# A change to a kernel

A Trainium2 kernel in raw Bass. Each change is traced through the code before it is run; then its result is given, and at the end why.

## The inputs

From the reference program:

~~~python
D_MODEL = 1024
BATCH = 1
SEQ = 512
DEPTH = 1
DEC_BATCH = 1
DEC_SEQ = 32
PAST_LEN = 512
CHUNK = 64
N_HEADS = 16
Q_LORA = 256
KV_LORA = 128
NOPE_DIM = 64
ROPE_DIM = 32
V_DIM = 64
QK_DIM = NOPE_DIM + ROPE_DIM
ROPE_THETA = 10000.0
Q_BLOCK = 128
LRU_WIDTH = D_MODEL
LRU_BLOCKS = 8
LRU_BLOCK_W = LRU_WIDTH // LRU_BLOCKS
LRU_CONV_W = 4
RG_C = 8.0
D_FF = 2816
FFN_CONV_W = 3
EPS = 1e-6
N_IN = Q_LORA + KV_LORA + ROPE_DIM + LRU_WIDTH + 2 * D_MODEL
IN_SPLITS = (Q_LORA,
             Q_LORA + KV_LORA,
             Q_LORA + KV_LORA + ROPE_DIM,
             Q_LORA + KV_LORA + ROPE_DIM + LRU_WIDTH,
             Q_LORA + KV_LORA + ROPE_DIM + LRU_WIDTH + D_MODEL)
kernel_name = 'hybrid_mla_rglru_convffn_stream_step'
~~~

The reference program's inputs, by name, type and shape:

~~~text
x_prompt: float32 [1, 512, 1024]
x_sample: float32 [1, 32, 1024]
cache_kv_latent: float32 [1, 1, 512, 128]
cache_k_rope: float32 [1, 1, 512, 32]
state_lru_h: float32 [1, 1, 1024]
state_lru_conv: float32 [1, 1, 3, 1024]
state_ffn_conv: float32 [1, 1, 2, 5632]
g_mix_norm: float32 [1, 1024]
w_in: float32 [1, 1024, 3488]
g_q_a: float32 [1, 256]
w_q_b: float32 [1, 256, 1536]
g_kv_a: float32 [1, 128]
w_kv_b: float32 [1, 128, 2048]
g_qn: float32 [1, 64]
g_qr: float32 [1, 32]
g_kn: float32 [1, 64]
g_kr: float32 [1, 32]
lru_conv_w: float32 [1, 4, 1024]
lru_conv_b: float32 [1, 1024]
w_rg: float32 [1, 8, 128, 128]
b_rg: float32 [1, 1024]
w_ig: float32 [1, 8, 128, 128]
b_ig: float32 [1, 1024]
lru_lambda: float32 [1, 1024]
w_out: float32 [1, 1024, 1024]
g_ffn_norm: float32 [1, 1024]
w_up: float32 [1, 1024, 5632]
ffn_conv_w: float32 [1, 3, 5632]
ffn_conv_b: float32 [1, 5632]
w_down: float32 [1, 2816, 1024]
~~~

## The kernel

This version passes the check below. Parts that the changes do not touch are left out, as marked.

~~~python
import numpy as np
import concourse.bass as bass
from concourse import mybir
from concourse.alu_op_type import AluOpType as ALU
F32 = mybir.dt.float32
F32R = mybir.dt.float32r
I32 = mybir.dt.int32
ACT = mybir.ActivationFunctionType
X = mybir.AxisListType.X
P = 128
D = 1024
KD = D // P
SEQ, DEC, PAST = 512, 32, 512
CHUNK = 64
NH, NOPE, ROPE, VD = 16, 64, 32, 64
QK = NOPE + ROPE
HR = ROPE // 2
QL, KVL = 256, 128
# ... lines 19 to 30 left out
LEAD = 4
NK = SEQ + PAST + DEC
NKT = NK // P + 1
LASTP = P - DEC
NT = SEQ // P
TOK = [(i * P, 0, P) for i in range(NT)] + [(S0, LASTP, DEC)]
NTT = len(TOK)
# ... lines 38 to 43 left out
NF = len(FIRST)
COLUMNS = {"U": LAT, "A": LAT + D, "B": LAT + 2 * D}
I_LAT, I_IN = 0, 4
I_G = I_IN + NF
I_OUT = I_G + 12
# ... lines 49 to 54 left out
NP_ = NH // 2
# ... lines 56 to 64 left out
        self.sem, self.n, self.term = sem, 0, 0
# ... lines 66 to 85 left out
def layer(nc, i, c, o):
    from contextlib import ExitStack
    ctx = ExitStack()
    with ctx:
# ... lines 90 to 100 left out
        ident = fixed("ident", [P, P])
        ones = fixed("ones", [P, P])
        rope = fixed("rope", [P, NTT, 2, ROPE])
        bc = fixed("bc", [P, KVL + QK + ROPE])
# ... lines 105 to 116 left out
        U = fixed("U", [P, KD, LEAD + T])
# ... lines 118 to 141 left out
        V = fixed("V", [P, 2, NKT, 3, VD])
        p_at = place
        Pn = fixed("Pn", [P, 3, SEQ])
        PT = fixed("PT", [P, 2, SEQ])
# ... lines 146 to 195 left out
        PS = ctx.enter_context(nc.psum_tensor("PS", [P, 8, 512], F32))
# ... lines 197 to 214 left out
        def sem(name):
            return ctx.enter_context(nc.semaphore(name))
# ... lines 217 to 234 left out
        s_latp, s_nn, s_krr = sem("latent_products"), sem("latent_normed"), sem("key_rotated")
# ... lines 236 to 241 left out
        s_tra, s_gqr = sem("kq_columns_left"), sem("query_gain_scaled")
        s_gp, s_gf, s_gt = sem("gate_half_product"), sem("gate_half_evacuated"), sem("gate_tanh")
# ... lines 244 to 246 left out
        s_v, s_vf = sem("v_product"), sem("v_evacuated")
        s_kqs, s_kqm = sem("kq_squares"), sem("kq_mean")
        s_kn, s_qn, s_qr = sem("k_normed"), sem("q_normed"), sem("q_rotated")
        s_tr, s_trf = sem("kq_transposed"), sem("kq_columns")
# ... lines 251 to 256 stand in the diff
        s_gc, s_sg, s_h2, s_hh, s_hl = sem("gate_conv"), sem("gate_silu"), sem("hidden"), sem("hidden_hi"), sem("hidden_lo")
        s_yt, s_yn, s_ysample = sem("y_transposed"), sem("y_natural"), sem("last_sample_natural")
        block = ctx.enter_context(nc.Block())
        w_in_k = i["w_in"][0].rearrange("(k p) n -> p k n", p=P)
        w_out_k = i["w_out"][0].rearrange("(k p) n -> p k n", p=P)
        w_up_k = i["w_up"][0].rearrange("(k p) n -> p k n", p=P)
        w_down_k = i["w_down"][0].rearrange("(k p) n -> p k n", p=P)
        w_q_k = i["w_q_b"][0].rearrange("(k p) n -> p k n", p=P)
        raw3 = raw[:, :, :].rearrange("p s (k n) -> p s k n", k=KD)
        HP = PAST // 2
        R2 = 2 * DEC
# ... lines 268 to 273 stand in the diff
        def _(sp):
            sp.dma_start(ident[:, :], c["ident"]).then_inc(s_ident, 16)
            for t, (c0, p0, n) in enumerate(TOK):
                src = i["x_prompt"][0, c0:c0 + n, :] if t < NT else i["x_sample"][0]
                sp.dma_start(xnat[p0:, t, :], src).then_inc(s_xt[t], 16)
# ... lines 279 to 292 left out
            def w_in_item(t):
                kind, n = FIRST[t - I_IN] if t < I_G else gate_of(t)
                sp.wait_ge(s_lo, t - 3)
                c0 = COLUMNS[kind] + n * P
                sp.dma_start(raw3[:, t % 4], w_in_k[:, :, c0:c0 + P]).then_inc(s_w[t % 4], 16)
            def w_out_item(t):
                c0 = (t - I_OUT) * P
                sp.wait_ge(s_lo, t - 3)
                sp.dma_start(raw3[:, t % 4], w_out_k[:, :, c0:c0 + P]).then_inc(s_w[t % 4], 16)
# ... lines 302 to 325 left out
            for t in range(I_IN + 11, I_G + 5):
# ... lines 327 to 335 left out
            w_in_item(I_G + 5)
# ... lines 337 to 363 left out
            sp.dma_start(o[1][0][:, m * P:(m + 1) * P], ynat[0:DEC, m % 2, NT, :]).then_inc(s_ylast, 16)
# ... lines 365 to 370 left out
        def _(pool):
            step = Count(s_pool)
            pool.wait_ge(s_xt[NT], 16)
            pool.dma_start(bc[:, 0:KVL], i["g_kv_a"].broadcast_to([P, KVL])).then_inc(s_const, 16)
            pool.dma_start(bc[:, KVL + NOPE:KVL + QK], i["g_qr"].broadcast_to([P, ROPE])).then_inc(s_const, 16)
            pool.dma_start(bc[:, KVL + QK:], i["g_kr"].broadcast_to([P, ROPE])).then_inc(s_const, 16)
# ... lines 377 to 388 left out
            def store_latents():
                pool.wait_ge(s_const, 16 * 8)
                pool.wait_ge(s_nn, NTT)
# ... lines 392 to 396 left out
                nc.gpsimd.tensor_tensor(k2, krot[:, 2, :, :], krot[:, 3, :, :], ALU.add).then_inc(s_krr, 1)
                pool.wait_ge(s_krr, 2)
                for c0, n, dst_p, dst_s in ((QL, KVL, o[2], o[7]), (QL + KVL, ROPE, o[3], o[8])):
                    pool.dma_start(dst_p[0, 0].rearrange("(t p) n -> p t n", p=P), nat[:, 0:NT, c0:c0 + n]).then_inc(s_lout, 16)
                    pool.dma_start(dst_s[0, 0], nat[LASTP:P, NT, c0:c0 + n]).then_inc(s_lout, 16)
            store_latents()
            def scale_rotation():
                pool.wait_ge(s_krr, 2)
                pool.wait_ge(s_gqr, 1)
                for half in range(2):
                    g = bc[:, KVL + NOPE + half * HR:KVL + NOPE + (half + 1) * HR]
# ... lines 408 to 413 stand in the diff
                pool.wait_ge(s_qn, q + 1)
                for n in range(2):
                    by = rope[:, :, n, :].unsqueeze(2).to_broadcast([P, NTT, 2, ROPE])
                    step.on(nc.gpsimd.tensor_tensor(rot[:, n, :, :, :], qr, by, ALU.mult))
                pool.wait_ge(s_pool, step.value())
                nc.gpsimd.tensor_tensor(q1, rot[:, 0, :, :, 0:HR], rot[:, 1, :, :, HR:], ALU.subtract)
                nc.gpsimd.tensor_tensor(q2, rot[:, 1, :, :, 0:HR], rot[:, 0, :, :, HR:], ALU.add).then_inc(s_qr, 1)
            def mix(p):
# ... lines 422 to 427 left out
                nc.gpsimd.tensor_tensor(h_p, h_p, o_p, ALU.add).then_inc(s_mix, 1)
# ... lines 429 to 444 left out
            sample_starts(1)
            conv_tail(5)
            sample_starts(2)
            conv_tail(6)
# ... lines 449 to 454 stand in the diff
                if p + 1 < NP_:
                    rotate(p + 1)
                if p == 0:
                    sample_starts(6)
# ... lines 459 to 464 left out
            for m in range(KD):
# ... lines 466 to 468 left out
                nc.gpsimd.tensor_tensor(x2ss[:, :], x2ss[:, :], sq2[:, m % 2, :], ALU.add).then_inc(s_ss2, 1)
# ... lines 470 to 488 left out
            for m in range(KD - 2):
                pool.wait_ge(s_yn, 2 * m + 2)
                pool.dma_start(y_p[:, :, m * P:(m + 1) * P], ynat[:, m % 2, 0:NT, :]).then_inc(s_yout[m % 2], 16)
                pool.dma_start(o[1][0][:, m * P:(m + 1) * P], ynat[0:DEC, m % 2, NT, :]).then_inc(s_yout[m % 2], 16)
# ... lines 493 to 496 left out
        def _(act):
# ... lines 498 to 500 left out
            def split_hi(t, slot, loaded, n=KD * P):
# ... lines 502 to 504 left out
                nc.scalar.activation(hi[:, slot % 2, 0:n], raw[:, slot % 4, 0:n], ACT.Copy).then_inc(s_hi, 1)
            def output_split_hi(r):
                t = I_OUT + r
                act.wait_ge(s_w[t % 4], 16 * (t // 4 + 1))
                nc.scalar.activation(out_hi[r - 2][:, :], raw[:, t % 4, :], ACT.Copy).then_inc(s_hi, 1)
            def rsqrt_guess(dst, src, sem_):
                link(nc.scalar.activation(dst, src, ACT.Ln))
                nc.scalar.activation(dst, dst, ACT.Exp, scale=-0.5).then_inc(sem_, 1)
            def xT_left(t):
                c0, _, n = TOK[t]
                act.wait_ge(s_xTd, t + 1)
                nc.scalar.activation(xT[:, 0:4, c0:c0 + n], PS[:, 2 * (t % 2), :].rearrange("p (k n) -> p k n", k=4)[:, :, 0:n],
                                     ACT.Copy).then_inc(s_xTa, 1)
            def x_hi(dst, k, g0):
                nc.scalar.activation(dst[:, k, :], xT[:, k, :], ACT.Copy, scale=vec[:, g0 + k:g0 + k + 1]).then_inc(s_xh, 1)
# ... lines 520 to 522 left out
            nc.scalar.activation(vec[:, 0:V_ALL], PS[:, 6, 0:V_ALL], ACT.Copy).then_inc(s_vec, 1)
# ... lines 524 to 531 left out
            for t, (c0, p0, n) in enumerate(TOK):
# ... lines 533 to 540 left out
            for t in range(NTT):
# ... lines 542 to 545 left out
                nc.scalar.activation(nat[:, t, :], PS[:, 3 + t, 0:LAT], ACT.Copy, scale=small[:, 3, t:t + 1])
# ... lines 547 to 580 left out
            def lru_exps(first, end):
                for n in range(first, end):
# ... lines 583 to 585 left out
                    if n > first:
                        lru_square(n - 1, step.value() - 1)
                lru_square(end - 1, step.value())
            def latent_columns(t):
                c0, _, n = TOK[t]
                act.wait_ge(s_lt, t + 3)
                bank = PS[:, 4 + t, :]
                for a in range(NQ):
                    nc.scalar.activation(cqT[:, a, c0:c0 + n], bank[:, a * P:a * P + n], ACT.Copy, scale=vec[:, V_GQA + a:V_GQA + a + 1])
                nc.scalar.activation(latT[:, c0:c0 + n], bank[:, 2 * P:2 * P + n], ACT.Copy)
                nc.scalar.activation(KT[NOPE:QK, 0, c0:c0 + n], bank[NOPE:QK, 3 * P:3 * P + n], ACT.Copy).then_inc(s_lta, 1)
            def last_states():
# ... lines 598 to 600 left out
                nc.scalar.activation(st[:, 0:2, blocks].rearrange("p a n -> p n a"), ends, ACT.Copy).then_inc(s_ends, 1)
            def lru_mults(first, end):
                for n in range(first, end):
# ... lines 604 to 611 left out
            def evacuate_kq(q, u, bank):
# ... lines 613 to 618 left out
                if u < 3:
                    dst = Kn[q % 2][:, 4 * u:4 * u + tiles, :, :].rearrange("p t h n -> p (t h n)")
                    nc.scalar.activation(dst, PS[:, bank, 0:tiles * P], ACT.Copy).then_inc(s_kqf, 1)
                else:
                    t0 = 2 * (u - 3)
                    dst = Qn[q % 2][:, t0:t0 + tiles, :, :].rearrange("p t h n -> p (t h n)")
                    nc.scalar.activation(dst, PS[:, bank, 0:tiles * 2 * QK], ACT.Copy).then_inc(s_kqf, 1)
# ... lines 626 to 639 left out
            def evacuate_v(q, u, bank):
                if u == 0 and q >= 2:
                    act.wait_ge(s_pv, q * 9 - 9)
                act.wait_ge(s_v, q * 3 + (u + 1))
                tiles, p0 = (4, 0) if u < 2 else (1, LASTP)
                dst = V[p0:, q % 2, 4 * u:4 * u + tiles, 0:3:2, :]
                nc.scalar.activation(dst, PS[p0:, bank, 0:tiles * P].rearrange("p (t h n) -> p t h n", h=2, n=VD), ACT.Copy).then_inc(s_vf, 1)
            def value_ones(s):
# ... lines 648 to 652 left out
                full = NKT - 1
                nc.scalar.activation(V[:, s, 0:full, 1, :], ones[:, 0:VD].unsqueeze(1).to_broadcast([P, full, VD]), ACT.Copy)
                nc.scalar.activation(V[LASTP:, s, full, 1, :], ones[LASTP:, 0:VD], ACT.Copy)
                nc.scalar.activation(V[0:LASTP, s, full, :, :].rearrange("p h n -> p (h n)"), zero[0:LASTP, 0:1].to_broadcast([LASTP, 3 * VD]),
                                     ACT.Copy).then_inc(s_clear, 1)
            def exps(p, n):
# ... lines 659 to 665 left out
                else:
                    nc.scalar.activation(Pn[:, 2, 0:HP], bank[:, 0:HP], ACT.Exp, bias=sm[:, 2:3])
                    nc.scalar.activation(Pn[0:R2, 2, HP:HP + DEC], bank[0:R2, HP:HP + DEC], ACT.Exp, bias=sm[0:R2, 2:3]).then_inc(s_e, 1)
            def probs_columns(p, n):
                act.wait_ge(s_pt, p * 9 + (n + 1))
                if p or n >= 2:
                    act.wait_ge(s_pv, p * 9 + n - 1)
                b = (n + p) % 2
                w = width(n) if n < 8 else 2 * P + R2
                nc.scalar.activation(PT[:, b, 0:w], PS[:, 6 + b, 0:w], ACT.Copy).then_inc(s_ptf, 1)
            def head_sums(p, h):
                act.wait_ge(s_pv, 9 * p + 4 * (h + 1))
# ... lines 678 to 683 stand in the diff
                    act.wait_ge(s_used, I_OUT)
                nc.scalar.activation(mxh[:, m, :], U[:, m, LEAD:], ACT.Copy, scale=0.5).then_inc(s_mh, 1)
            def columns_left(q, v, bank):
                par, bank = q % 2, PS[:, bank, :]
                act.wait_ge(s_tr, q * 5 + (v + 1))
                if v < 2:
                    last = nc.scalar.activation(KT[0:NOPE, 2 * par + 1, v * 512:(v + 1) * 512], bank[NOPE:, :], ACT.Copy,
                                                scale=gkn[NOPE:, :])
                else:
                    if q == 0:
                        act.wait_ge(s_m2, KD)
                    last = nc.scalar.activation(QT[0:QK, 2 * par, 0:SEQ], bank[0:QK, :], ACT.Copy)
                last.then_inc(s_tra, 1)
            def attend(p):
                kq, following = p + 2 < NP_, p + 1 < NP_
                for n in range(9):
                    if n < 8:
                        exps(p, n + 1)
                    elif following:
                        exps(p + 1, 0)
                    probs_columns(p, n)
                    if kq and n < 3:
# ... lines 706 to 713 left out
                    if n == 1 and 1 <= p <= 5:
                        act.wait_ge(s_gf, 4 * p)
                        gate_tanh(gate(*gate_of(15 + 2 * p)))
                        split_item(17 + 2 * p)
                    if following and n == 3:
                        columns_left(p + 1, 0, 0)
                        columns_left(p + 1, 1, 1)
                    if following and n == 5:
# ... lines 722 to 726 left out
                    if n == 4 and kq:
# ... lines 728 to 730 left out
                    if n == 7:
                        head_sums(p, 0)
                        if kq:
                            squares_queries(p + 2)
                    if n == 6:
                        if p == 0:
                            value_ones(1)
                        if following:
                            evacuate_v(p + 1, 0, 1)
                            act.wait_ge(s_gf, 2 * (fills(p)[0] - I_G) + 2)
# ... lines 741 to 744 left out
                        mixed_hi(3 + n)
                    if p == 7 and n == 8:
                        mixed_hi(6)
                if following:
# ... lines 749 to 754 stand in the diff
                if g == 2:
                    latent_columns(0)
                    latent_columns(1)
                split_item(I_IN + g + 2)
# ... lines 759 to 793 left out
            for p in range(NP_):
# ... lines 795 to 797 left out
            for m in range(KD):
# ... lines 799 to 801 left out
                nc.scalar.activation(x2h[:, m, :], xT[:, m, :], ACT.Copy, scale=vec[:, V_GFF + m:V_GFF + m + 1]).then_inc(s_xh, 1)
# ... lines 803 to 810 left out
            nc.scalar.activation(stT[0:64, :], PS[0:64, 7, 0:P], ACT.Copy).then_inc(s_stc, 1)
            def up_block(it, b):
                for r in range(4):
                    if b or r > 1:
                        split_hi(it * 4 + (I_UP + 4 * b + r + 2), r + 2, it * 16 + 16 * (10 + b + (r + 2) // 4))
                    elif r == 0:
# ... lines 817 to 825 left out
            def y_natural(m, s):
                act.wait_ge(s_yt, m + 1)
                act.wait_ge(s_yout[s], 32 * (m // 2))
                nc.scalar.activation(ynat[:, s, 0:NT, :], PS[:, 4 + 2 * s, :].rearrange("p (a b) -> p a b", a=NT), ACT.Copy).then_inc(s_yn, 1)
                nc.scalar.activation(ynat[0:DEC, s, NT, :], PS[0:DEC, 5 + 2 * s, 0:P], ACT.Copy).then_inc(s_yn, 1)
            for m in range(KD):
# ... lines 832 to 835 left out
                if m == 0:
                    act.wait_ge(s_stT, 2)
                    st_rows = PS[0:2 * NU, 7, 0:2 * P].rearrange("p (a b) -> p a b", a=2)
                    nc.scalar.activation(st2T[0:2 * NU, :, :], st_rows, ACT.Copy).then_inc(s_stc, 1)
# ... lines 840 to 843 left out
            for part in range(2):
                act.wait_ge(s_yt, last + 1 + part)
                nc.scalar.activation(ynat[:, s, 2 * part:2 * part + 2, :], PS[:, (6, 0)[part], 0:2 * P].rearrange("p (a b) -> p a b", a=2), ACT.Copy).then_inc(s_yn, 1)
            act.wait_ge(s_ysample, 1)
            act.dma_start(o[1][0][:, last * P:(last + 1) * P], ynat[0:DEC, s, NT, :]).then_inc(s_ylast, 16)
        @block.vector
        def _(dve):
# ... lines 851 to 875 left out
            for t, (c0, _, n) in enumerate(TOK):
                dve.wait_ge(s_xTd, t + 1)
                nc.vector.tensor_copy(xT[:, 4:8, c0:c0 + n], PS[:, 2 * (t % 2) + 1, :].rearrange("p (k n) -> p k n", k=4)[:, :, 0:n]).then_inc(s_xTv, 1)
# ... lines 879 to 895 left out
            nc.vector.tensor_copy(rsT[:, S0:], PS[:, 1, 0:DEC]).then_inc(s_rs, 1)
# ... lines 897 to 916 left out
            def latent_norms():
                dve.wait_ge(s_const, 16 * 8)
                ts(bc[:, KVL + NOPE:KVL + QK], bc[:, KVL + NOPE:KVL + QK], SCALE, None, ALU.mult).then_inc(s_gqr, 1)
# ... lines 920 to 924 left out
            def latent_tile(t):
# ... lines 926 to 928 left out
                stt(nat[:, t, QL + KVL:], nat[:, t, QL + KVL:], rs[2], bc[:, KVL + QK:], ALU.mult, ALU.mult).then_inc(s_nn, 1)
            def conv(n):
# ... lines 931 to 935 left out
                stt(c_n, u_n[:, 4:4 + T], w[3], c_n, ALU.mult, ALU.add).then_inc(s_uc, 1)
            def lru_m2(n):
                dve.wait_ge(s_a2, n + 1)
                stt(th(n), a2[:, n % 3, :], 1.0, th(n), ALU.add, ALU.mult).then_inc(s_m2, 1)
            def recurrence(n):
                a_n = U[:, n, LEAD:]
                dve.wait_ge(s_h0, n + 1)
                nc.vector.tensor_tensor_scan(a_n, a_n, uc(n), 0.0, ALU.mult, ALU.add).then_inc(s_rec, 1)
# ... lines 944 to 950 left out
            def past_columns():
                dve.wait_ge(s_lt, 1)
                nc.vector.tensor_copy(latT[:, SEQ:SEQ + PAST], PS[:, 4, :]).then_inc(s_lte, 1)
                dve.wait_ge(s_lt, 2)
                nc.vector.tensor_copy(KT[NOPE:QK, 0, SEQ:SEQ + PAST], PS[NOPE:QK, 5, :]).then_inc(s_lte, 1)
            def latent_columns(t):
                c0, _, n = TOK[t]
                dve.wait_ge(s_lt, t + 3)
                bank = PS[:, 4 + t if t < NT else 0, :]
                for a in range(NQ):
                    ts(cqT[:, a, c0:c0 + n], bank[:, a * P:a * P + n], vec[:, V_GQA + a:V_GQA + a + 1], None, ALU.mult)
                k0 = c0 if t < NT else SEQ + PAST
# ... lines 963 to 966 left out
            NKH, NQH = 2 * NKT, 2 * NTT
            def key_sums(q):
                dve.wait_ge(s_kqs, q * 2 + 1)
                nc.vector.tensor_reduce(small[:, 0, 0:NKH], sq3, X, ALU.add).then_inc(s_kqm, 1)
            def query_sums(q):
                dve.wait_ge(s_kqs, q * 2 + 2)
                nc.vector.tensor_reduce(small[:, 0, NKH:NKH + NQH], sq4[:, :, 0:NOPE], X, ALU.add)
                link(nc.vector.tensor_reduce(small[:, 0, NKH + NQH:NKH + 2 * NQH], sq4[:, :, NOPE:], X, ALU.add))
                ts(small[:, 0, 0:NKH + NQH], small[:, 0, 0:NKH + NQH], 1.0 / NOPE, EPS, ALU.mult, ALU.add)
                ts(small[:, 0, NKH + NQH:NKH + 2 * NQH], small[:, 0, NKH + NQH:NKH + 2 * NQH], 1.0 / ROPE, EPS,
                   ALU.mult, ALU.add).then_inc(s_kqm, 1)
            def inverse_roots(q):
                dve.wait_ge(s_kqm, q * 2 + 2)
                rsqrt(small[:, 1, 0:38], small[:, 0, 0:38], small[:, 2, 0:38])
            def normalise_keys(q):
                kn3 = Kn[q % 2][:, :, :, :].rearrange("p t h n -> p (t h) n")
                y = small[:, 1, :].unsqueeze(2)
                tt(kn3, kn3, y[:, 0:NKH].to_broadcast([P, NKH, NOPE]), ALU.mult).then_inc(s_kn, 1)
            def normalise_queries(q):
                qn3 = Qn[q % 2][:, :, :, :].rearrange("p t h n -> p (t h) n")
                y = small[:, 1, :].unsqueeze(2)
                tt(qn3[:, :, NOPE:], qn3[:, :, NOPE:], y[:, NKH + NQH:NKH + 2 * NQH].to_broadcast([P, NQH, ROPE]), ALU.mult)
                tt(qn3[:, :, 0:NOPE], qn3[:, :, 0:NOPE], y[:, NKH:NKH + NQH].to_broadcast([P, NQH, NOPE]), ALU.mult).then_inc(s_qn, 1)
            def columns(q, v, bank):
                par, bank = q % 2, PS[:, bank, :]
                dve.wait_ge(s_tr, q * 5 + (v + 1))
                if v < 3:
                    k0, c0, n = (v * 512, 0, 512) if v < 2 else (SEQ + PAST, LASTP, DEC)
                    for h in range(2 if v == 2 else 1):
                        ins = ts(KT[0:NOPE, 2 * par + h, k0:k0 + n], bank[h * NOPE:(h + 1) * NOPE, c0:c0 + n],
                                 gkn[h * NOPE:(h + 1) * NOPE, :], None, ALU.mult)
                        if v == 2:
                            ins = nc.vector.tensor_copy(QT[0:QK, 2 * par + h, S0:], bank[0:QK, P + h * DEC:P + (h + 1) * DEC])
                else:
                    ins = nc.vector.tensor_copy(QT[0:QK, 2 * par + 1, 0:SEQ], bank[0:QK, :])
                ins.then_inc(s_trf, 1)
            def row_max(p, n):
# ... lines 1004 to 1007 left out
                else:
                    link(nc.vector.tensor_reduce(sm[:, 3:4], bank[:, 0:HP], X, ALU.max, negate=True))
                    nc.vector.tensor_reduce(sm[0:R2, 4:5], bank[0:R2, HP:HP + DEC], X, ALU.max, negate=True)
                    link(nc.vector.tensor_copy(sm[0:R2, 5:6], sm[R2:, 3:4]))
                    link(tt(sm[0:R2, 2:3], sm[0:R2, 3:4], sm[0:R2, 4:5], ALU.min))
                    link(tt(sm[0:R2, 2:3], sm[0:R2, 2:3], sm[0:R2, 5:6], ALU.min))
                    nc.vector.tensor_copy(sm[R2:, 2:3], sm[0:R2, 2:3]).then_inc(s_mx, 1)
            def split_item(t):
                split_lo(t, t)
            def gate_half(item, j):
                kind, m = gate_of(item)
                if j == 0:
                    dve.wait_ge(s_gp, item - I_G + 1)
                    if kind == "A" and m >= 3:
                        dve.wait_ge(s_mix, m - 2)
                else:
                    dve.wait_ge(s_used, item + 1)
                cols = slice(j * HT, (j + 1) * HT)
                tt(gate(kind, m)[:, cols], PS[:, j, 0:HT], rsT[:, cols], ALU.mult).then_inc(s_gf, 1)
            def gated_values(p, h):
                g_p = gate("A", p)[rows(h), 0:SEQ]
                dve.wait_ge(s_gt, gate_count("A", p))
# ... lines 1030 to 1036 stand in the diff
                    stt(g_p, g_p, 1.0, bank[rows(h), :], ALU.add, ALU.mult)
                    last = nc.vector.tensor_copy(sums[rows(h), S0:], bank[rows(1 - h), :])
                last.then_inc(s_o, 1)
            def gated_recurrence(p):
                h_p = U[:, p, LEAD:]
                dve.wait_ge(s_ends, 1)
                dve.wait_ge(s_gt, gate_count("B", p))
                stt(h_p, gate("B", p), 1.0, h_p, ALU.add, ALU.mult).then_inc(s_hb, 1)
# ... lines 1045 to 1054 left out
            def attend(p):
                kq, following = p + 2 < NP_, p + 1 < NP_
                gate_items = fills(p)
                for n in range(9):
                    if n == 6 and following:
                        columns(p + 1, 4, 0)
                    if n < 7:
# ... lines 1062 to 1080 stand in the diff
                            columns(p + 1, 1, 1)
                        if p:
                            sums_inverse(p - 1, 0)
# ... lines 1084 to 1090 stand in the diff
                        if p:
                            sums_inverse(p - 1, 1)
                        else:
                            recurrence(6)
# ... lines 1095 to 1101 stand in the diff
                    if n == 5 and following:
                        columns(p + 1, 2, 0)
                    if n == 7:
                        gated_recurrence(p)
                        if kq:
# ... lines 1107 to 1109 left out
                        if len(gate_items) == 2:
                            gate_half(gate_items[1], 0)
                    if n == 8:
                        if kq:
                            query_sums(p + 2)
                        if len(gate_items) == 2:
                            gate_half(gate_items[1], 1)
                    if p == 6 and n >= 6:
                        mixed_lo(n - 6)
                    if p == 7 and n < 3:
                        mixed_lo(3 + n)
# ... lines 1121 to 1129 stand in the diff
                dst = U[:, n, LEAD:] if kind == "U" else gate(kind, n)
                tt(halves(dst), pair(g), halves(rsT[:, :]), ALU.mult).then_inc(s_free, 1)
            dve.wait_ge(s_nat, NTT)
            link(tt(lsq[:, :, :], nat[:, :, QL:], nat[:, :, QL:], ALU.mult))
            nc.vector.tensor_reduce(small[:, 0, NTT:2 * NTT], lsq[:, :, 0:KVL], X, ALU.add)
            link(nc.vector.tensor_reduce(small[:, 0, 2 * NTT:3 * NTT], lsq[:, :, KVL:], X, ALU.add))
# ... lines 1136 to 1172 left out
            query_sums(0)
            inverse_roots(0)
            for q in range(3, 6):
                lru_m2(q)
            normalise_keys(0)
            normalise_queries(0)
# ... lines 1179 to 1194 left out
            recurrence(5)
            columns(0, 4, 3)
            row_max(0, 0)
            row_max(0, 1)
# ... lines 1199 to 1204 stand in the diff
            dve.wait_ge(s_ri, NP_)
            o_p, h_p = gate("A", 7), U[:, 7, LEAD:]
            dve.wait_ge(s_o, 3 * NP_)
            link(tt(o_p, o_p, sums[:, :], ALU.mult))
            dve.wait_ge(s_hb, NP_)
            tt(h_p, h_p, o_p, ALU.add).then_inc(s_mix, 1)
            mixed_lo(7)
            output_split_lo(3)
            for m in range(KD):
                x_m = xT[:, m, :]
                dve.wait_ge(s_used, I_OUT + m + 1)
                tt(halves(x_m), up_pair(m % 4), halves(x_m), ALU.add).then_inc(s_free, 1)
# ... lines 1217 to 1223 left out
            ts(halves(nrm[:, 0, :]), PS[:, 4:6, 0:HT], 1.0 / D, EPS, ALU.mult, ALU.add).then_inc(s_ms, 1)
# ... lines 1225 to 1227 left out
            def up_block(it, b):
                carried = vec[:, F_S:F_S + 2 * NU].rearrange("p (s m) -> p m s", s=2)
                out_ = st2[:, :, :].rearrange("p (a b) m -> p m a b", a=2)
                for r in range(4):
                    j, is_value = divmod(r, 2)
                    u_r = upx[:, r, :]
                    dst = uct[:, 2 * is_value + j, :]
# ... lines 1235 to 1239 left out
                    elif r == 0:
# ... lines 1241 to 1247 left out
                    link(ts(dst, u_r[:, 2:2 + T], w[0], bias if is_value else None, ALU.mult, ALU.add) if is_value
                         else ts(dst, u_r[:, 2:2 + T], w[0], None, ALU.mult))
                    link(stt(dst, u_r[:, 3:3 + T], w[1], dst, ALU.mult, ALU.add))
                    tail = u_r[:, LEAD + T - 72:].rearrange("p (a b) -> p a b", b=36)[:, :, 34:36]
                    step.on(nc.vector.tensor_copy(out_[:, bass.ds(it * 2 + (2 * b + m0), 1)][:, 0], tail))
                    stt(dst, u_r[:, 4:4 + T], w[2], dst, ALU.mult, ALU.add).then_inc(s_gc, 1)
# ... lines 1254 to 1256 left out
            for m in range(KD):
# ... lines 1258 to 1263 left out
                if m == KD - 1:
                    for j in range(2):
                        dve.wait_ge(s_used, I_DOWN + 3 * (m + 1) + j)
                        cols = slice(j * HT, (j + 1) * HT)
                        tt(yT[:, m % 2, cols], PS[:, 2 * (m % 2) + j, 0:HT], xT[:, m, cols], ALU.add).then_inc(s_free, 1)
                    break
                dve.wait_ge(s_used, I_DOWN + 3 * (m + 1))
                tt(halves(yT[:, m % 2, :]), pair(m), halves(xT[:, m, :]), ALU.add).then_inc(s_free, 1)
# ... lines 1272 to 1274 left out
            nc.vector.tensor_copy(ynat[0:DEC, s, NT, :], PS[0:DEC, 1, 0:P]).then_inc(s_ysample, 1)
        @block.tensor
        def _(pe):
            mm = nc.tensor.matmul
            def product(x_h, x_l, rank, items, ready=None, midway=None, at_k=KD - 1):
                total = items[-1][2] + items[-1][3]
                for t, slot, k0, nk in items:
                    pe.wait_ge(s_lo, t + 1)
                    for k in range(nk):
# ... lines 1284 to 1288 left out
                        for w, x, first in ((hi, x_h, True), (hi, x_l, False), (lo, x_h, False)):
                            for j in range(2):
                                last = mm(PS[:, 2 * rank + j, 0:HT], w[:, slot % 2, cols], x[:, k0 + k, j * HT:(j + 1) * HT],
                                          start=(k0 + k == 0 and first), stop=(k0 + k == total - 1 and w is lo))
# ... lines 1293 to 1310 left out
            for t4 in range(4):
# ... lines 1312 to 1324 left out
                if t4 == 2:
                    pe.wait_ge(s_rsn, 1)
                    for t, (c0, p0, n) in enumerate(TOK):
                        dst = PS[:, 0, c0:c0 + n] if t < NT else PS[:, 1, 0:n]
# ... lines 1329 to 1359 left out
            def keys_queries(q, u, bank):
# ... lines 1361 to 1363 left out
                for a in range(TILES[u]):
                    if u < 3:
                        t = 4 * u + a
                        k0 = t * P if t < NKT - 1 else NK - P
                        last = mm(bank[:, a * P:(a + 1) * P], latT[:, k0:k0 + P], wkv[:, q % 2, 0, :], start=True, stop=True)
                    else:
                        c0, p0, n = TOK[2 * (u - 3) + a]
                        for k in range(NQ):
                            last = mm(bank[:, a * 2 * QK:(a + 1) * 2 * QK], cqT[:, k, c0 - p0:c0 - p0 + P], wq[:, q % 2, k, :],
                                      start=(k == 0), stop=(k == NQ - 1))
                last.then_inc(s_kq, 1)
            def transpose_kq(q, v, bank):
                par, bank = q % 2, PS[:, bank, :]
# ... lines 1377 to 1380 left out
                if v < 2:
                    for a in range(4):
                        last = nc.tensor.transpose(bank[:, a * P:(a + 1) * P],
                                                   Kn[par][:, 4 * v + a, :, :].rearrange("p h n -> p (h n)"), ident[:, :])
                elif v == 2:
                    nc.tensor.transpose(bank[:, 0:P], Kn[par][:, NKT - 1, :, :].rearrange("p h n -> p (h n)"), ident[:, :])
                    for h in range(2):
                        last = nc.tensor.transpose(bank[0:QK, P + h * DEC:P + (h + 1) * DEC], Qn[par][LASTP:, NT, h, :],
                                                   ident[LASTP:, LASTP:])
                else:
                    for a in range(4):
                        last = nc.tensor.transpose(bank[0:QK, a * P:(a + 1) * P], Qn[par][:, a, v - 3, :], ident[:, :])
                last.then_inc(s_tr, 1)
            def values_in(q, u, bank):
                if u == 0:
                    pe.wait_ge(s_wv[q % 2], 32 * (q // 2) + 32)
                for a in range(TILES[u]):
                    t = 4 * u + a
                    k0 = t * P if t < NKT - 1 else NK - P
                    last = mm(PS[:, bank, a * P:(a + 1) * P], latT[:, k0:k0 + P], wkv[:, q % 2, 1, :], start=True, stop=True)
                last.then_inc(s_v, 1)
            def gate_half(item, j):
                pe.wait_ge(s_lo, item + 1)
                for k in range(KD):
                    cols = slice(k * P, (k + 1) * P)
                    for w, x, first in ((hi, xnh, True), (hi, xnl, False), (lo, xnh, False)):
                        last = mm(PS[:, j, 0:HT], w[:, item % 2, cols], x[:, k, j * HT:(j + 1) * HT],
                                  start=(k == 0 and first), stop=(k == KD - 1 and w is lo))
                last.then_inc(s_used if j else s_gp, 1)
            def scores(p, n):
# ... lines 1411 to 1413 left out
                par, bank = p % 2, score_bank(p, n)
                if n == 0:
                    pe.wait_ge(s_trf, p * 4 + 4)
                    pe.wait_ge(s_tra, p * 3 + 3)
                if n == 0 and p == 1:
                    pe.wait_ge(s_mask1, 32)
                if n < 8:
                    w = width(n)
                    mm(bank[:, 0:w], QT[0:QK + NT, 2 * par + h, t * P:(t + 1) * P], KT[0:QK + NT, 2 * par + h, 0:w],
                       start=True, stop=True).then_inc(s_s, 1)
                else:
                    for h in range(2):
                        q_s, k_s = QT[0:QK, 2 * par + h, S0:], KT[0:QK, 2 * par + h, :]
                        r0, r1 = slice(h * DEC, (h + 1) * DEC), slice((2 + h) * DEC, (3 + h) * DEC)
                        mm(bank[r0, 0:HP], q_s, k_s[:, SEQ:SEQ + HP], start=True, stop=True)
                        mm(bank[r1, 0:HP], q_s, k_s[:, SEQ + HP:SEQ + PAST], start=True, stop=True)
                        last = mm(bank[r0, HP:HP + DEC], q_s, k_s[:, SEQ + PAST:], start=True, stop=True)
                    last.then_inc(s_s, 1)
            def transpose_probs(p, n):
# ... lines 1433 to 1438 left out
                for a in range(n % 4 + 1 if n < 8 else 2):
                    last = nc.tensor.transpose(bank[:, a * P:(a + 1) * P], Pn[:, n % 3, a * P:(a + 1) * P], ident[:, :])
                if n == 8:
                    last = nc.tensor.transpose(bank[:, 2 * P:2 * P + R2], Pn[0:R2, 2, HP + DEC - P:HP + DEC], ident[0:R2, 0:R2])
                last.then_inc(s_pt, 1)
            def values(p, n):
                h, t = divmod(n, 4)
                par, b = p % 2, (n + p) % 2
                pe.wait_ge(s_ptf, p * 9 + (n + 1))
                if n == 0:
                    pe.wait_ge(s_vf, p * 3 + 3)
# ... lines 1450 to 1452 left out
                    pe.wait_ge(s_o, 3 * p - 2 + h)
                    pe.wait_ge(s_sum, 2 * p - 1 + h)
                if n < 8:
                    for a in range(t + 1):
# ... lines 1457 to 1469 stand in the diff
                    pe.wait_ge(s_ml, k + 1)
                    cols = slice(k * P, (k + 1) * P)
                    for w, x, first in ((w_hi, mxh, True), (w_hi, mxl, False), (w_lo, mxh, False)):
                        for j in range(2):
                            last = mm(PS[:, 2 * (r % 4) + j, 0:HT], w[:, cols], x[:, k, j * HT:(j + 1) * HT],
                                      start=(k == 0 and first), stop=(k == KD - 1 and w is w_lo))
                return last
            def attend(p):
                kq, following = p + 2 < NP_, p + 1 < NP_
                gate_items = fills(p)
                first, second = gate_items[0] if gate_items else 0, gate_items[1] if len(gate_items) == 2 else 0
                for n in range(9):
                    if n < 7:
                        scores(p, n + 2)
# ... lines 1484 to 1495 stand in the diff
                    if p == NP_ - 1 and 1 <= n <= EARLY:
                        if n == 1:
                            pe.wait_ge(s_vf, 3 * NP_)
                            pe.wait_ge(s_trf, 4 * NP_)
                            pe.wait_ge(s_lo, I_OUT + 1)
                        output_product(0, n - 1, 1)
                    if kq and n == 0:
                        pe.wait_ge(s_vf, 3 * p + 2)
                        keys_queries(p + 2, 0, 0)
                        pe.wait_ge(s_vf, 3 * p + 3)
                        keys_queries(p + 2, 1, 1)
                    if kq and n in (1, 2):
# ... lines 1508 to 1524 stand in the diff
                        transpose_kq(p + 1, 4, 0)
                        pe.wait_ge(s_tra, 3 * (p + 1) + 3)
                        values_in(p + 1, 0, 1)
                    if second and n == 7:
                        pe.wait_ge(s_trf, 4 * (p + 1) + 4)
                        gate_half(second, 0)
                    if second and n == 8:
                        pe.wait_ge(s_vf, 3 * (p + 1) + 1)
                        gate_half(second, 1)
                if following:
                    for u in (1, 2):
                        if second:
                            pe.wait_ge(s_gf, 2 * (second - I_G) + u)
                        elif u == 1:
                            pe.wait_ge(s_trf, 4 * (p + 1) + 4)
                        else:
                            pe.wait_ge(s_vf, 3 * (p + 1) + 1)
# ... lines 1542 to 1550 left out
            for g, (kind, n) in enumerate(FIRST):
# ... lines 1552 to 1560 left out
                if g == 2:
                    pe.wait_ge(s_nat, NTT)
                    pe.wait_ge(s_nn, NTT)
# ... lines 1564 to 1587 left out
            pe.wait_ge(s_tra, 3)
# ... lines 1589 to 1593 left out
            for p in range(NP_):
                attend(p)
            for r in range(3):
                if r == 1:
                    pe.wait_ge(s_e, 9 * NP_)
                if r:
                    pe.wait_ge(s_o, 3 * NP_ - 3 + r)
                    pe.wait_ge(s_sum, 2 * NP_ - 2 + r)
                pe.wait_ge(s_lo, I_OUT + r + 1)
                output_product(r, 0 if r else EARLY, KD - 1 if r else KD - 1 - EARLY)
            for r in range(3):
                output_product(r, KD - 1, 1).then_inc(s_used, 1)
            for r in range(3, KD):
                if r == 3:
                    pe.wait_ge(s_o, 3 * NP_)
                else:
                    pe.wait_ge(s_free, G_OUT + r - 3)
                pe.wait_ge(s_lo, I_OUT + r + 1)
                output_product(r, 0, KD).then_inc(s_used, 1)
            def x2_sums():
                pe.wait_ge(s_ss2, KD)
                nc.tensor.transpose(PS[0:64, 7, 0:P], st[:, :, :].rearrange("p a b -> p (a b)"), ident[:, :]).then_inc(s_stT, 1)
                for j in range(2):
                    last = mm(PS[:, 4 + j, 0:HT], ones[:, :], x2ss[:, j * HT:(j + 1) * HT], start=True, stop=True)
# ... lines 1618 to 1629 left out
            def y_transpose(m):
# ... lines 1631 to 1634 left out
                elif m == 1:
                    pe.wait_ge(s_stc, 2)
                for t, (c0, _, n) in enumerate(TOK):
                    dst = PS[0:n, 4 + 2 * s, t * P:(t + 1) * P] if t < NT else PS[0:n, 5 + 2 * s, 0:P]
                    last = nc.tensor.transpose(dst, yT[:, s, c0:c0 + n], ident[:, :])
                last.then_inc(s_yt, 1)
            def last_product(m):
                x_parts = ((hi, hh), (hi, hl), (lo, hh))
                for j, q in ((None, 0), (None, 1), (0, 2), (1, 2)):
                    k0, slot = KD * q, (3 * m + q) % 2
                    pe.wait_ge(s_lo, I_DOWN + 3 * m + q + 1)
                    for k in range(k0, min(k0 + KD, KF)):
                        cols = slice((k - k0) * P, (k - k0 + 1) * P)
                        for n, (w, x) in enumerate(x_parts):
                            for jj in (0, 1) if j is None else (j,):
                                last = mm(PS[:, 2 * (m % 2) + jj, 0:HT], w[:, slot, cols], x[:, k, jj * HT:(jj + 1) * HT],
# ... lines 1651 to 1654 left out
            def last_y(m):
                s = m % 2
                pe.wait_ge(s_yn, 2 * m - 2)
                for part in range(2):
                    pe.wait_ge(s_free, G_DOWN + m + 1 + part)
                    for t, (c0, _, n) in list(enumerate(TOK))[2 * part:2 + 3 * part]:
                        dst = PS[0:n, (6, 0)[part], t % 2 * P:(t % 2 + 1) * P] if t < NT else PS[0:n, 1, 0:P]
                        last = nc.tensor.transpose(dst, yT[:, s, c0:c0 + n], ident[:, :])
                    last.then_inc(s_yt, 1)
            for m in range(KD):
# ... lines 1665 to 1671 left out
                if m == 0:
                    pe.wait_ge(s_gc, NU)
                    pe.wait_ge(s_stc, 1)
                    for a in range(2):
                        last = nc.tensor.transpose(PS[0:2 * NU, 7, a * P:(a + 1) * P],
                                                   st2[:, 2 * a:2 * a + 2, :].rearrange("p a b -> p (a b)"), ident[:, :])
# ... lines 1678 to 1684 left out
_OUTS = [(1, SEQ, D), (1, DEC, D),
         (1, 1, SEQ, KVL), (1, 1, SEQ, ROPE), (1, 1, D), (1, 1, 3, D), (1, 1, 2, 2 * FF),
         (1, 1, DEC, KVL), (1, 1, DEC, ROPE), (1, 1, D), (1, 1, 3, D), (1, 1, 2, 2 * FF)]
def constants():
# ... lines 1689 to 1698 left out
    return {"ident": np.eye(P, dtype=np.float32), "rope": rope.reshape(P, -1), "kmask": kmask, "qmask": qmask}
# ... lines 1700 to 1718 left out
~~~

## The check

Each version is built for the chip and then run in the instruction-level simulator with its race detector on. The run must end, and the outputs must be finite and agree with the reference within bounds. A version can fail by a data race, a semaphore race, a deadlock, NaN or inf, wrong values, a read of memory that it has not written, or a refusal by the build. The simulator fills memory that was never written with NaN and refuses most reads of bytes that still belong to an earlier tile.

## Change 1, to the kernel above

~~~diff
--- before.py
+++ after.py
@@ -251,6 +251,7 @@
         s_s, s_mx, s_e = sem("scores"), sem("score_max"), sem("exps")
         s_pt, s_ptf = sem("probs_transposed"), sem("probs_columns")
         s_pv, s_o, s_sum, s_ri = sem("values"), sem("gated_values"), sem("exp_sums_copied"), sem("exp_sums_inverse")
+        s_fold, s_es, s_sv = sem("sample_fold_ready"), sem("sample_parts_copied"), sem("sample_values")
         s_hb, s_mix, s_mh, s_ml = sem("gated_recurrence"), sem("mixed"), sem("mixed_hi"), sem("mixed_lo")
         s_x2q, s_ss2, s_x2t = sem("x2_squares"), sem("x2_squares_added"), sem("x2_sums")
         s_x2z = sem("x2_sums_cleared")
@@ -268,6 +269,8 @@
         TILES = (4, 4, 1, 2, 2, 1)
         def width(n):
             return (n % 4 + 1) * P if n < 8 else HP + DEC
+        SP0 = 2 * P + R2
+        fold = bc[:, 0:R2]
         def one(t, n, *rest):
             return t[(slice(None), bass.ds(n, 1)) + rest] if not isinstance(n, int) else t[(slice(None), slice(n, n + 1)) + rest]
         @block.sync
@@ -408,6 +411,9 @@
                     g = g.unsqueeze(1).unsqueeze(1).to_broadcast([P, NTT, 2, HR])
                     step.on(nc.gpsimd.tensor_tensor(rope[:, :, :, half * HR:(half + 1) * HR], rope_in[:, :, :, :], g, ALU.mult))
                 pool.wait_ge(s_pool, step.value())
+            def sample_fold():
+                pool.wait_ge(s_nn, NTT)
+                nc.gpsimd.tensor_tensor(fold, ident[:, 0:R2], ident[:, R2:], ALU.add).then_inc(s_fold, 1)
             def rotate(q):
                 qr = Qn[q % 2][:, :, :, NOPE:]
                 q1, q2 = Qn[q % 2][:, :, :, NOPE:NOPE + HR], Qn[q % 2][:, :, :, NOPE + HR:]
@@ -449,6 +455,7 @@
             conv_tail(7)
             scale_rotation()
             rotate(0)
+            sample_fold()
             for n in range(3, 6):
                 sample_starts(n)
             for p in range(NP_):
@@ -678,6 +685,10 @@
                 if h == 0 and p:
                     act.wait_ge(s_mix, p)
                 nc.scalar.activation(sums[rows(h), 0:SEQ], values_bank(h)[rows(1 - h), :], ACT.Copy).then_inc(s_sum, 1)
+            def sample_parts(p):
+                b = p % 2
+                act.wait_ge(s_pv, 9 * p + 9)
+                nc.scalar.activation(PT[:, b, SP0:SP0 + P], PS[:, 6 + b, SP0:SP0 + P], ACT.Copy).then_inc(s_es, 1)
             def mixed_hi(m):
                 act.wait_ge(s_mix, m + 1)
                 if m == 0:
@@ -749,6 +760,7 @@
                     evacuate_v(p + 1, 1, 0)
                     evacuate_v(p + 1, 2, 1)
                 head_sums(p, 1)
+                sample_parts(p)
             for g, (kind, n) in enumerate(FIRST[:10]):
                 if kind == "U":
                     first_tap(g, n)
@@ -1030,7 +1042,7 @@
                 dve.wait_ge(s_pv, 9 * p + 4 * (h + 1))
                 stt(g_p, g_p, 1.0, values_bank(h)[rows(h), :], ALU.add, ALU.mult).then_inc(s_o, 1)
             def gated_sample(p):
-                dve.wait_ge(s_pv, 9 * p + 9)
+                dve.wait_ge(s_sv, p + 1)
                 for h in range(2):
                     bank = PS[:, 6 + p % 2, SEQ - R2 + h * DEC:SEQ - R2 + (h + 1) * DEC]
                     g_p = gate("A", p)[rows(h), S0:]
@@ -1062,19 +1074,18 @@
                         row_max(p, n + 2)
                     elif following:
                         row_max(p + 1, n - 7)
-                    if n == 0:
-                        if p == 0:
-                            query_sums(1)
-                            inverse_roots(1)
-                        elif following:
-                            normalise_keys(p + 1)
-                    if n == 1:
-                        if p == 0:
-                            normalise_keys(1)
-                        elif following:
-                            normalise_queries(p + 1)
-                    if n == 2 and p == 0:
-                        normalise_queries(1)
+                    if n == 0 and p:
+                        gated_sample(p - 1)
+                    if n == 0 and p == 0:
+                        query_sums(1)
+                    if n == 0 and following:
+                        inverse_roots(p + 1)
+                    if n == 1 and following:
+                        normalise_keys(p + 1)
+                    if n == 2 and following:
+                        normalise_queries(p + 1)
+                    if p == 6 and n in (1, 2):
+                        gate_half(gate_items[0], n - 1)
                     if n == 3:
                         if following:
                             columns(p + 1, 0, 0)
@@ -1084,7 +1095,7 @@
                         else:
                             lru_input(6)
                             lru_input(7)
-                        if following:
+                        if kq:
                             gate_half(gate_items[0], 0)
                     if n == 4:
                         gated_values(p, 0)
@@ -1095,7 +1106,7 @@
                             recurrence(7)
                         if 1 <= p <= 5:
                             split_item(17 + 2 * p)
-                        if following:
+                        if kq:
                             gate_half(gate_items[0], 1)
                     if n == 4 and p == 0:
                         split_item(I_IN + 13)
@@ -1121,9 +1132,6 @@
                     if p == 7 and n == 8:
                         mixed_lo(6)
                 gated_values(p, 1)
-                if kq:
-                    inverse_roots(p + 2)
-                gated_sample(p)
             def evacuate_first(g):
                 kind, n = FIRST[g]
                 dve.wait_ge(s_used, I_IN + g + 1)
@@ -1199,6 +1207,7 @@
             key_sums(1)
             for p in range(NP_):
                 attend(p)
+            gated_sample(7)
             sums_inverse(7, 0)
             output_split_lo(2)
             sums_inverse(7, 1)
@@ -1457,13 +1466,20 @@
                         last = mm(values_bank(h)[:, t * P:(t + 1) * P], V[:, par, a, h:h + 2, :].rearrange("p h n -> p (h n)"),
                                   PT[:, b, a * P:(a + 1) * P], start=(a == 0), stop=(a == t))
                 else:
-                    for h in range(2):
-                        dst = PS[:, 6 + b, SEQ - R2 + h * DEC:SEQ - R2 + (h + 1) * DEC]
-                        for a in range(5):
-                            c0 = (a % 2) * P + (a // 2) * R2 + h * DEC if a < 4 else 2 * P + h * DEC
-                            last = mm(dst, V[:, par, 4 + a, h:h + 2, :].rearrange("p h n -> p (h n)"), PT[:, b, c0:c0 + DEC],
-                                      start=(a == 0), stop=(a == 4))
+                    for a in range(3):
+                        for g in range(4 if a < 2 else 2):
+                            tile, h = 4 + a + 2 * (g // 2) if a < 2 else NKT - 1, g % 2
+                            c0 = a * P + g * DEC
+                            last = mm(PS[g * DEC:(g + 1) * DEC, 6 + b, SP0:SP0 + P], PT[:, b, c0:c0 + DEC],
+                                      V[:, par, tile, h:h + 2, :].rearrange("p h n -> p (h n)"),
+                                      start=(a == 0), stop=(a == (1 if g >= 2 else 2)))
                 last.then_inc(s_pv, 1)
+            def sample_values(p):
+                b = p % 2
+                if p == 0:
+                    pe.wait_ge(s_fold, 1)
+                pe.wait_ge(s_es, p + 1)
+                mm(PS[:, 6 + b, SEQ - R2:SEQ], PT[:, b, SP0:SP0 + P], fold, start=True, stop=True).then_inc(s_sv, 1)
             def output_product(r, k0, nk):
                 w_hi, w_lo = (out_hi[r - 2], out_lo[r - 2]) if r in (2, 3) else (hi[:, r % 2, :], lo[:, r % 2, :])
                 for k in range(k0, k0 + nk):
@@ -1484,12 +1500,14 @@
                     elif following:
                         scores(p + 1, n - 7)
                     transpose_probs(p, n)
+                    if n == 0 and p:
+                        sample_values(p - 1)
                     if following and n == 3:
                         for v in range(2):
                             if kq:
                                 pe.wait_ge(s_kqf, 6 * (p + 2) + 5 + v)
                             else:
-                                pe.wait_ge(s_vf, 3 * p + 2 + v)
+                                pe.wait_ge(s_gf, 2 * (first - I_G) + v + 1)
                             transpose_kq(p + 1, v, v)
                     if n:
                         values(p, n - 1)
@@ -1508,17 +1526,24 @@
                         for u in (2 * n, 2 * n + 1):
                             pe.wait_ge(s_kqf, 6 * (p + 2) + u - 1)
                             keys_queries(p + 2, u, u % 2)
-                    if following and n == 3:
+                    if p == 6 and n < 2:
+                        pe.wait_ge(s_vf, 3 * p + 2 + n)
+                        gate_half(first, n)
+                    if kq and n == 3:
                         pe.wait_ge(s_trf, 4 * (p + 1) + 1)
                         pe.wait_ge(s_tra, 3 * (p + 1) + 1)
                         gate_half(first, 0)
-                    if following and n == 4:
+                    if kq and n == 4:
                         pe.wait_ge(s_trf, 4 * (p + 1) + 2)
                         pe.wait_ge(s_tra, 3 * (p + 1) + 2)
                         gate_half(first, 1)
                     if following and n == 5:
                         for v in (2, 3):
-                            pe.wait_ge(s_gf, 2 * (first - I_G) + v - 1)
+                            if kq:
+                                pe.wait_ge(s_gf, 2 * (first - I_G) + v - 1)
+                            else:
+                                pe.wait_ge(s_trf, 4 * (p + 1) + v - 1)
+                                pe.wait_ge(s_tra, 3 * (p + 1) + v - 1)
                             transpose_kq(p + 1, v, v % 2)
                     if following and n == 6:
                         pe.wait_ge(s_trf, 4 * (p + 1) + 3)
~~~

### Trace

1. The hunks in order.
- Semaphores `s_fold`, `s_es`, `s_sv` are added.
- `SP0 = 2 * P + R2` = 320, and `fold = bc[:, 0:R2]` aliases columns 0:64 of `bc`.
- Pool gains `sample_fold()` after `rotate(0)`; it reads `ident`, writes `fold` and increments `s_fold`.
- ACT gains `sample_parts(p)` at the end of `attend(p)`: PSUM bank 6+p%2, columns 320:448, into `PT[:, b, 320:448]`, incrementing `s_es`.
- DVE `gated_sample` waits on `s_sv` at p+1 instead of `s_pv`.
- DVE moves `gated_sample(p - 1)`, `inverse_roots(p + 1)` and both normalisations to n = 0, 1, 2 of the following `attend`. The gate halves of p = 6 move to n = 1, 2.
- The tail of DVE `attend` loses `inverse_roots(p + 2)` and `gated_sample(p)`; `gated_sample(7)` follows the loop.
- PE `values(p, 8)` has operands exchanged and writes four quadrants; `sample_values(p)` is defined.
- PE `attend` calls `sample_values(p - 1)` at n = 0, and the bank 0/1 waits for p = 6 change.

2. `fold` storage. `bc` is `KVL + QK + ROPE` = 256 columns wide; columns 0:128 hold `g_kv_a`. Does the overwrite destroy a gain still in use? `sample_fold` waits `s_nn` >= NTT, and `s_nn` is incremented by the final instruction of each `latent_tile`. The query gain starts at column 192 and the key gain at 224, clear of 0:64. PE waits `s_fold` before its first use, and `ident` entered the transposes from which the latents came. The overwrite closes on `pool.wait_ge(s_nn, NTT)`.

3. The sample product arithmetic. For a = 0, g runs 0..3 with c0 = 0, 32, 64, 96, and tiles 4, 4, 6, 6. For a = 1, c0 = 128..224 and tiles 5, 5, 7, 7. For a = 2, g is 0, 1 with c0 = 256, 288 and tile 8. The old formula for h = 0 paired tiles 4..8 with c0 = 0, 128, 64, 192, 256, the same pairs. Each g owns one 32-partition quadrant of bank 6+b, so do the starts of g = 1..3 spoil g = 0? The Trainium skill's PSUM page says `first_mm` clears bits over the bank for the quadrants written only, so the groups are independent. Each `stop` falls on its group's last matmul.

4. The fold product. Part row r = 32g + q, and `fold[r, j]` is 1 where r mod 64 = j, giving j = 32h + q because h = g%2. The output is [128, 64] at columns 448:512, with row c equal to column c of `V[..., h:h + 2, :]`. That is the layout `gated_sample` reads at `SEQ - R2 + h * DEC`. Shapes agree: K = 128, M = 128, N = 64. Values are right if the product runs.

5. Reuse of `PT[:, b, 320:448]`. For p = 1, `sample_values(0)` reads slot 0 at n = 0. The next ACT write reaching those columns is `probs_columns(1, 3)`, width 512, slot (3+1)%2 = 0. It waits `s_pv` >= 9 + 2 = 11, the increment of `values(1, 1)`, issued on PE after `sample_values(0)`; the TensorE page states that MATMULs complete in program order. The earlier side is covered by `act.wait_ge(s_pv, 9 * p + 9)`.

6. Bank 6+p%2 between engines. `values(p, 8)` follows the `s_ptf` count 9p+9, so ACT has left the bank. `sample_parts` follows `s_pv`, the fold matmul follows `s_es`, and `gated_sample` follows `s_sv`. The next bank user is `transpose_probs(p + 1, 1)`. Its waits stand in lines left out (1433 to 1438), so its ordering after the DVE read stays undecided here. `transpose_probs(p + 1, 0)` takes bank 6+(p+1)%2, the other one.

7. The normalisation chain. For p = 0, `query_sums(1)`, `inverse_roots(1)`, then n = 1 keys and n = 2 queries. For p = 3, `query_sums(4)` ran at n = 8 of p = 2, `inverse_roots(4)` at n = 0 waits `s_kqm` >= 10, and the next writes of `small[:, 0]` come at the end of p = 3. For p = 6, `inverse_roots(7)` uses sums made at p = 5. PE needs the keys at n = 3 and queries at n = 5, both later, and every index is covered once.

8. The p = 6 gate halves. PE waits `s_vf` >= 20 for bank 0 and 21 for bank 1, which are the evacuations of u = 1 and u = 2 of q = 6. DVE evacuates at n = 1 and 2, and `transpose_kq(7, 0/1)` waits the two `s_gf` counts. At n = 5, banks 0 and 1 are released by `s_trf` 29, 30 and `s_tra` 22, 23. Both banks have their consumers ordered.

9. Counts of the new semaphores, with `NP_ = NH // 2` = 8.
- `s_es`: `sample_parts(p)` runs at the end of ACT `attend` for p = 0..7, so 8 increments.
- `s_sv`: the only increment is in `sample_values`. The only call is `if n == 0 and p: sample_values(p - 1)`. Trips: p = 0 gives none; p = 1 gives sample 0; p = 4 gives sample 3; p = 7 gives sample 6. That is 7 increments.
- Waits: `gated_sample(p - 1)` at p = 1 needs 1, and at p = 7 needs 7; both are met. The call after the loop, `gated_sample(7)`, needs 8.

10. Could sample 7 be folded elsewhere? After PE's `for p in range(NP_): attend(p)` the printed lines go to `for r in range(3):` and `output_product`, with no such call. The left-out lines are unchanged, and `sample_values` did not exist in the passing kernel, so they cannot call it. No other line increments `s_sv`, which stops at 7.

11. Consequence. DVE blocks at `dve.wait_ge(s_sv, 8)`. `s_o` stops at 3·7 + 2 = 23, while PE at r = 3 waits `s_o` >= 24, and earlier at r = 2 waits `s_sum` and `s_o` counts of at most 23. DVE never reaches `sums_inverse(7, 0)`, so Pool's last mix, ACT's last `mixed_hi` and the `mixed_lo` of column 7 never come. PE already waits `s_ml` >= 8 in `output_product(r, KD - 1, 1)`. Nothing can release DVE.

12. Weighing. The buffer moves, arithmetic and middle-trip waits close; the bank wait of step 6 is unseen. The missing eighth increment is certain on every schedule and needs no hidden line. The forecast is a run in which all pairs up to p = 7 proceed and the engines then stop at `gated_sample(7)`.

Verdict before the run: it deadlocks (chance of passing: 3 in 100).

### Result

The version deadlocked.

~~~text
DeadlockException: Deadlock detected!
simulate(): machine quiescent with 12 timeline(s) still parked — deadlock:
  The program has branches, so an instruction said to be still to come may never run.
  Core 0: DVE is stuck at I-3256 (TensorScalarPtr, kernel.py:1049): sample_values (Sem204) is 7 and must be >= 8. Everything found on this core that adds to it has run; PE I-6535 (Matmult, kernel.py:1482) is the last in program order.
  Core 0: ACT is stuck at I-1850 (Activation, kernel.py:696): mixed (Sem206) is 7 and must be >= 8. DVE I-3273 (TensorTensor, kernel.py:1219) would add 1, but comes 12 instructions after I-3256, where DVE is stuck.
  Core 0: PL is stuck at I-638 (Memset, kernel.py:470): mixed_lo (Sem208) is 7 and must be >= 8. DVE I-3275 (TensorScalarPtr, kernel.py:1066) would add 1, but comes 13 instructions after I-3256, where DVE is stuck.
  Core 0: SP is s
~~~

## Trying a fix

Step 9 found it: DVE's `gated_sample(7)` needs `sample_values` (Sem204) at 8, and PE's calls for p = 1 to 7 give 7. ACT's `mixed` wait and Pool's `mixed_lo` wait follow from DVE's stop. The repair supplies sample 7's fold after PE's `attend` loop.

~~~diff
--- before.py
+++ after.py
@@ -1619,4 +1619,5 @@
             for p in range(NP_):
                 attend(p)
+            sample_values(NP_ - 1)
             for r in range(3):
                 if r == 1:
~~~

The call waits for `s_es` at 8, which ACT's `sample_parts(7)` supplies from `s_pv` at 72, and brings `s_sv` to 8. Bank 7 is next written at r = 3, after `s_o` reaches 24. The remaining risk is storage: a left-out output split may reuse `PT` after `s_pv` alone, or a later bank or buffer race may appear past the stop. A pass is more likely than not. Chance of passing: 77 in 100.

The patched version passed the check.

The run confirms the cause: with the eighth fold issued, every wait is met and the outputs agree. The patched version was not run on a chip. The patch cures the fault. It makes PE wait for `s_es` at 8 before the first tail product, which does not need that copy. A later place must still come before PE's wait at r = 2 for `s_lo` at `I_OUT` + 3: the split for that item is DVE's `output_split_lo(2)`, which follows `gated_sample(7)`, so a fold placed after that wait would deadlock again. The forecast's worry about `PT` was a guess at left-out lines.

## Why change 1 failed

The deciding rule is that a wait for a count needs that many increments issued, on any schedule. The code settles it. Before the change, `gated_sample(p)` waited for `s_pv` at 9p + 9, which `values(p, 8)` supplies within the same trip, so the last sample needed no call after the loop.

A chip would hang too: the count comes from the code, and the Trainium skill's page on debugging hangs lists an unsatisfiable set of semaphore waits as a cause. Not run on a chip.

The trace in hindsight. The forecast was right, by the real cause; steps 9 and 10 decided it. Two steps contain false words. Step 1 says that DVE moves "both normalisations" to the following `attend`; only `gated_sample` and `inverse_roots` move there, while `normalise_keys(p + 1)` and `normalise_queries(p + 1)` stay in `attend(p)`, one value of n later for p > 0. Step 11 says that "Pool's last mix" never comes; the missing eighth `mixed` is DVE's own, the `tt(h_p, h_p, o_p, ALU.add).then_inc(s_mix, 1)` after its loop, and Pool is already past its loop, at the wait for `mixed_lo`. Step 11 is also wrong that PE already waits for `s_ml` at 8: PE stops earlier, at r = 2, where `pe.wait_ge(s_lo, I_OUT + r + 1)` needs the split of `output_split_lo(2)`, which DVE issues only after `gated_sample(7)`. The body of that split is left out, and the printed message ends before PE's line, so this is read from the order of the calls. Step 6 rested on left-out lines for the next user of the bank. The patched version settles that doubt only for the simulator.

To carry over. When a per-iteration producer is moved into the following iteration, count its calls against the consumer's over the whole loop, and look on each engine for the call that serves the last iteration after the loop.
